# A change to a kernel

A Trainium2 kernel in raw Bass. Each change is traced through the code before it is run; then its result is given, and at the end why.

## The inputs

From the reference program:

~~~python
D_MODEL = 1024
BATCH = 1
SEQ = 256
DEPTH = 2
N_EVEN = (DEPTH + 1) // 2
N_ODD = DEPTH // 2
DN_ALPHA = (2.0 * DEPTH) ** 0.25
DN_BETA = (8.0 * DEPTH) ** -0.25
LN_EPS = 1e-5
NEG = -1e30
Q_BLOCK = 128
GM_WIDTH = D_MODEL // 2
GM_GROUPS = 4
GM_GROUP_DIM = GM_WIDTH // GM_GROUPS
GM_CHUNK = 128
MLA_HEADS = 8
MLA_NOPE = 64
MLA_ROPE = 32
MLA_V = 64
MLA_Q_RANK = D_MODEL // 4
MLA_KV_RANK = D_MODEL // 8
ROPE_BASE = 10000.0
AB_IN = 2 * GM_WIDTH + MLA_Q_RANK + MLA_KV_RANK + MLA_ROPE
AB_MIX = GM_WIDTH + MLA_HEADS * MLA_V
AB_SPLITS = (GM_WIDTH, 2 * GM_WIDTH, 2 * GM_WIDTH + MLA_Q_RANK,
             2 * GM_WIDTH + MLA_Q_RANK + MLA_KV_RANK)
NSA_HEADS = 16
NSA_GROUPS = 2
NSA_HPG = NSA_HEADS // NSA_GROUPS
NSA_DH = 64
NSA_CMP_LEN = 32
NSA_CMP_STRIDE = 16
NSA_CMP_HIDDEN = 256
NSA_SEL_LEN = 64
NSA_TOPK = 8
NSA_SEL_QBLOCK = 64
NSA_WINDOW = 512
NSA_BRANCHES = 3
NSA_KV = NSA_GROUPS * NSA_DH
C_MIX = NSA_HEADS * NSA_DH
NSA_FORCE = 1e4
MOE_GROUPS = 4
TOP_K = 2
def setup_inputs(seed=0):
    out = dict(first_inputs(seed))
    for name, value in second_inputs(seed + 1).items():
        if name != "x":
            out[name + "_2"] = value
    return out
def setup_inputs(seed=0):
    import zlib
    import numpy as np
    out = dict(_drawn_inputs(seed))
    spreads = {}
    factors = {'ab_gm_ln_b': 3.218,
     'ab_mla_q_norm': 4.335,
     'c_gate_b': 2.726,
     'mlstm_b_i_2': 45.608,
     'mlstm_norm_w_2': 3.019,
     'norm_xattn_w_2': 8.0,
     'norm_mem_w_2': 3.113,
     'norm_final_w_2': 8.411}
    for name, (base, spread) in spreads.items():
        noise = np.random.default_rng([zlib.crc32(name.encode()), seed]).standard_normal(out[name].shape)
        drawn = base * np.exp(spread * noise) if base else spread * noise
        out[name] = __import__('jax').numpy.asarray(drawn.astype(out[name].dtype))
    for name, factor in factors.items():
        out[name] = (out[name] * factor).astype(out[name].dtype)
    return out
~~~

## The kernel

This version passes the check below. Parts that the changes do not touch are left out, as marked.

~~~python
import math
from contextlib import ExitStack
import numpy as np
import concourse.bass as bass
from concourse import mybir
F32 = mybir.dt.float32
F32R = mybir.dt.float32r
I32 = mybir.dt.int32
U32 = mybir.dt.uint32
ALU = mybir.AluOpType
ACT = mybir.ActivationFunctionType
AX_X = mybir.AxisListType.X
P = 128
TOK = 256
TT = TOK // P
# ... lines 16 to 19 left out
HIGHS = 3
NEG = -1e30
DEPTH = 2
DN_ALPHA = (2.0 * DEPTH) ** 0.25
LN_EPS = 1e-5
RMS_EPS = 1e-6
class Signal:
    def __init__(self, sem):
        self.sem, self.count, self.base = sem, 0, 0
    def up(self, n=1):
        self.count += n
        return self.sem, n
    def at(self, n):
        assert n > 0
        return self.sem, self.base + n
    def now(self):
        return self.sem, self.count
# ... lines 37 to 40 left out
        self.spare, self.highs = core.sb_twice("weights_high", [P, HIGHS, SLOT])
# ... lines 42 to 54 left out
    def next(self, src, split=False):
# ... lines 56 to 67 left out
class Tile:
# ... lines 69 to 74 left out
    def round_high(self, act):
# ... lines 76 to 78 left out
        self.ring.nc.scalar.activation(self.high, self.whole, ACT.Copy).then_inc(self.ring.high_ready, 1)
# ... lines 80 to 82 left out
    def wait(self, pe):
# ... lines 84 to 94 left out
class Core:
# ... lines 96 to 102 left out
    def sb(self, name, shape, dt=F32, ctx=None):
# ... lines 104 to 106 left out
    def sb_twice(self, name, shape, ctx=None):
# ... lines 108 to 114 left out
    def sig(self, name):
        if name not in self.signals:
            self.signals[name] = Signal(self.new_sem(name))
        return self.signals[name]
    def link(self, eng, ins):
        name = {self.nc.vector: "dve", self.nc.scalar: "act", self.nc.gpsimd: "pool"}[eng]
        s = self.sig(f"{name}_step")
        ins.then_inc(*s.up())
        eng.wait_ge(*s.now())
    def dve(self, ins):
        self.link(self.nc.vector, ins)
# ... lines 126 to 129 left out
    def join(self, pool=True):
# ... lines 131 to 134 left out
        def _(pe):
            pe.drain().then_inc(*s.up())
            pe.wait_ge(s.sem, total)
        @self.block.scalar
        def _(act):
            act.drain().then_inc(*s.up())
            act.wait_ge(s.sem, total)
        @self.block.vector
        def _(dve):
            dve.drain().then_inc(*s.up())
            dve.wait_ge(s.sem, total)
        if pool:
            @self.block.gpsimd
            def _(pool):
                pool.drain().then_inc(*s.up())
                pool.wait_ge(s.sem, total)
        for x in self.signals.values():
            x.base = x.count
def constants(c):
    nc = c.nc
    c.ident = c.sb("ident", [P, P])
# ... lines 156 to 162 left out
    c.recip = c.sb("recip", [P, 8])
# ... lines 164 to 173 left out
    c.psum = c.ctx.enter_context(nc.psum_tensor("psum", [P, 8, 512], F32))
    x_landed = c.sig("params_landed")
    @c.block.gpsimd
    def _(pool):
        nc.gpsimd.memset(c.ident[:, :], 0.0)
        nc.gpsimd.memset(c.tri01[:, :], 1.0)
        nc.gpsimd.memset(c.ones[:, :], 1.0)
        c.pool(nc.gpsimd.memset(c.mask[:, :], 0.0))
        pool.drain()
        nc.gpsimd.affine_select(out=c.ident[:, :], in_=c.ident[:, :], compare_op=ALU.not_equal, fill=1.0,
                                base=0, pattern=[[-1, P]], channel_multiplier=1)
        nc.gpsimd.affine_select(out=c.tri01[:, :], in_=c.tri01[:, :], compare_op=ALU.is_ge, fill=0.0,
# ... lines 186 to 194 stand in the diff
    landed = c.sig(name)
    @c.block.gpsimd
    def _(pool):
        for dst, src in items:
            pool.dma_start(dst, src, allow_slow_non_contiguous=True).then_inc(*landed.up(16))
def load_params(c, items):
    landed = c.sig("params_landed")
    @c.block.scalar
    def _(act):
        for dst, src in items:
            act.dma_start(dst, src, allow_slow_non_contiguous=True).then_inc(*landed.up(16))
# ... lines 206 to 212 stand in the diff
    high = c.sig("turned_high")
    @c.block.tensor
    def _(pe):
# ... lines 216 to 231 stand in the diff
                continue
            if len(dst.shape) == 3:
                src = src.rearrange("p (a b) -> p a b", a=dst.shape[1])
            eng.wait_ge(*turned.at(g + 1))
            copy(dst, src).then_inc(*copied[name].up())
    @c.block.scalar
    def _(act):
        copies(act, "act", lambda d, s: nc.scalar.activation(d, s, ACT.Copy))
    @c.block.vector
    def _(dve):
        copies(dve, "dve", nc.vector.tensor_copy)
    if join:
        c.join()
def split_copy(c, name, eng, dst, src, ready, high, done):
    hi, lo = dst
    if name == "act":
        eng.wait_ge(*ready)
        c.nc.scalar.activation(hi, src, ACT.Copy).then_inc(*high.up())
    else:
        done_now = done.up()
        eng.wait_ge(high.sem, high.base + done.count - done.base)
        c.nc.vector.tensor_tensor(lo, src, hi.bitcast(F32), ALU.subtract).then_inc(*done_now)
def rows_to_columns(c, src, dst, n, join=True):
# ... lines 255 to 258 left out
    groups = []
    for k in range(0, n, 2):
        kk = min(2, n - k)
        ins = [src[:, t, j * P:(j + 1) * P] for j in range(k, k + kk) for t in range(TT)]
        groups.append((ins, dst[:, k:k + kk, :].rearrange("p k t -> p (k t)"), "dve" if k % 4 else "act"))
    transpose_stage(c, groups, join)
def norm_stage(c, items, join=True, done=None):
# ... lines 266 to 287 left out
    def _(act):
        for j, it in enumerate(items):
            n = it["src"].shape[1]
            act.wait_ge(*have_stats.at(j + 1))
            nc.scalar.activation(c.rstd[:, j, 0:n, :], c.var[:, j, 0:n, :], ACT.Sqrt).then_inc(*have_rstd.up())
# ... lines 293 to 329 left out
    def _(act):
        if landed is not None:
            act.wait_ge(*landed)
        for t in range(TT):
            junk = c.psum[:, 4 * j + 2 * t:4 * j + 2 * t + 2, :].rearrange("p a b -> p (a b)")
            nc.scalar.activation(junk, src[:, t, :], ACT.Square, accum_out=c.stats[:, j, t, 0:1])
        act.drain().then_inc(*summed.up())
    @c.block.vector
    def _(dve):
        if landed is not None:
            dve.wait_ge(*landed)
        for t in range(TT):
            nc.vector.tensor_tensor(y[:, t, :], src[:, t, :], gain, ALU.mult)
        dve.wait_ge(*summed.now())
        nc.vector.tensor_scalar(var, ss, 1.0 / D, RMS_EPS, ALU.mult, ALU.add).then_inc(*rooted.up())
    @c.block.scalar
    def _(act):
        act.wait_ge(*rooted.now())
        nc.scalar.activation(r, var, ACT.Sqrt).then_inc(*rooted.up())
    @c.block.vector
    def _(dve):
        dve.wait_ge(*rooted.now())
        inverse_root(c, r, var, c.newton[:, 0:TT, :])
        for t in range(TT):
            nc.vector.tensor_scalar(c.diag[:, j, t, :], c.ident[:, :], c.rstd[:, j, t, :], None, ALU.mult)
        dve.drain().then_inc(*ready.up())
def rms_columns(c, parts, join=True):
    nc = c.nc
    turned, high, done = c.sig("rms_turned"), c.sig("rms_high"), c.sig("rms_split")
    groups = [(j, y, dst, k, t) for j, y, dst in parts for k in (0, 4) for t in range(TT)]
    bank = lambda g: 4 * groups[g][0] + g % 4
    @c.block.tensor
    def _(pe):
        for g, (j, y, dst, k0, t) in enumerate(groups):
            pe.wait_ge(*c.sig(f"rms_diagonal_{j}").now())
            for i in range(4):
                last = nc.tensor.matmul(c.psum[:, bank(g), i * P:(i + 1) * P], y[:, t, (k0 + i) * P:(k0 + i + 1) * P],
                                        c.diag[:, j, t, :], start=True, stop=True)
            last.then_inc(*turned.up())
    def copies(eng, which, copy):
        for g, (j, y, dst, k0, t) in enumerate(groups):
# ... lines 371 to 374 left out
            elif g % 2 == which:
                eng.wait_ge(*turned.at(g + 1))
                copy(at(dst), result)
    @c.block.scalar
    def _(act):
        copies(act, 0, lambda d, s: nc.scalar.activation(d, s, ACT.Copy))
    @c.block.vector
    def _(dve):
        copies(dve, 1, nc.vector.tensor_copy)
# ... lines 384 to 387 left out
        self.xT, self.w, self.n0, self.width, self.who, self.take = xT, w, n0, width, who, take
# ... lines 389 to 393 left out
        src = k_tiles(self.w)[:, :, self.n0:self.n0 + self.width]
# ... lines 395 to 398 left out
class Rows(Job):
    def multiply(self, c, pe, pair):
        for i, tile in enumerate(self.tiles):
            tile.wait(pe)
# ... lines 403 to 416 left out
class RowsLater(Rows):
    def __init__(self, xT, w, n0, width, who, take, ready):
        super().__init__(xT, w, n0, width, who, take)
        self.columns_ready = ready
    def multiply(self, c, pe, pair):
        pe.wait_ge(*self.columns_ready())
        super().multiply(c, pe, pair)
class Cols(Job):
    def multiply(self, c, pe, pair):
        tile, = self.tiles
        tile.wait(pe)
# ... lines 428 to 442 left out
        self.fill, self.who, self.take, self.tiles = fill, who, take, []
# ... lines 444 to 452 left out
        self.src, self.who, self.take, self.tiles = src, who, take, None
# ... lines 454 to 467 left out
        self.who, self.run = who, run
def split(eng, name, tiles):
    for tile in tiles:
        if tile.s is not None and name not in tile.split_by:
            tile.round_high(eng) if name == "act" else tile.leave_low(eng)
            tile.split_by.add(name)
def claim(c, jobs):
    jobs = [x for x in jobs if not isinstance(x, Step)]
# ... lines 476 to 480 left out
    def _(act):
        split(act, "act", tiles)
    @c.block.vector
    def _(dve):
        split(dve, "dve", tiles)
def projection(c, jobs, join=True, then=None):
    taken = {"act": c.sig("results_taken_act"), "dve": c.sig("results_taken_dve")}
    order, jobs = jobs, [x for x in jobs if not isinstance(x, Step)]
# ... lines 489 to 491 left out
    def _(pe):
        for j, job in enumerate(jobs):
            if j >= 4:
                w0 = jobs[j - 4].who
                pe.wait_ge(*taken[w0].at(sum(x.who == w0 for x in jobs[:j - 3])))
            job.multiply(c, pe, j % 4)
# ... lines 498 to 510 left out
    def _(act):
        takes(act, "act")
    @c.block.vector
    def _(dve):
        takes(dve, "dve")
# ... lines 516 to 519 left out
def attention(c, batches, n, dv, q, k, v, out, scale, bias, paired=True, causal=True, gated=None, join=True, ahead=(), weight=None, then=None, between={}, third=None):
# ... lines 521 to 528 left out
    probs, turned, copied = c.sig("probs_ready"), c.sig("probs_turned"), c.sig("turned_probs_copied")
# ... lines 530 to 533 left out
    groups, of_unit = [], []
    for u, (j, h) in enumerate(units):
        blocks = [(i, s) for i in range(4) for s in range(kts[j])]
# ... lines 537 to 543 left out
    def _(pe):
# ... lines 545 to 553 left out
        def turn(g):
            u, blocks = groups[g]
            pe.wait_ge(*probs.at(g + 1))
            if g >= 2:
                pe.wait_ge(*copied.at(g - 1))
# ... lines 559 to 561 left out
            last.then_inc(*turned.up())
        def pv(g):
            u, blocks = groups[g]
            j, h = units[u]
            t, b = batches[j]
            pe.wait_ge(*copied.at(g + 1))
# ... lines 568 to 587 left out
    def _(act):
# ... lines 589 to 602 left out
        for u in range(len(units)):
            mine = of_unit[u]
            more = len(of_unit[u + 1]) if gated is None and u + 1 < len(units) else 0
            for x, g in enumerate(mine):
                act.wait_ge(*turned.at(g + 1))
                if g >= PTS:
                    act.wait_ge(*pv_group.at(g - PTS + 1))
                nc.scalar.activation(PT[g % PTS], c.psum[:, 4 + g % 2, :], ACT.Copy).then_inc(*copied.up())
# ... lines 611 to 615 left out
    def _(dve):
# ... lines 617 to 642 left out
        def prepare(u):
# ... lines 644 to 646 left out
            if u >= 4:
                dve.wait_ge(*turned.at(last_group[u - 4]))
# ... lines 649 to 657 left out
            elif gated is not None:
                nc.vector.scalar_tensor_tensor(dst, sc, scale, gated[0](t, nk), ALU.mult, ALU.mult).then_inc(*scaled.up())
# ... lines 660 to 686 left out
GM_W, GM_G = 512, 4
MLA_H, MLA_NOPE, MLA_ROPE, MLA_V = 8, 64, 32, 64
MLA_QK = MLA_NOPE + MLA_ROPE
MLA_QR, MLA_KVR = 256, 128
# ... lines 691 to 701 left out
def post_norm(c, columns=True):
# ... lines 703 to 705 left out
    def _(dve):
        dve.wait_ge(*landed)
    norm_stage(c, [dict(src=c.x[:, :, :], dst=c.x[:, :, :], kind="ln", eps=LN_EPS, gain=c.gain[:, :],
                        bias=c.bias[:, :])], join=False, done=done)
    if columns:
        transpose_stage(c, [([c.x[:, t, (k + i) * P:(k + i + 1) * P] for i in range(4)], c.xT[:, k:k + 4, t * P:(t + 1) * P],
                             "dve" if k else "act") for t in range(TT) for k in (0, 4)],
                        join=False, before=lambda g: done.at(g // 2 + 1))
# ... lines 714 to 725 left out
def ab_mixer(c, cat, ctx, ahead):
    nc, arg = c.nc, c.arg
# ... lines 728 to 732 left out
    lowT = sb("lowT", [P, (MLA_QR + MLA_KVR) // P, TOK])
    gm_g, gm_b = sb("gm_g", [P, GM_W]), sb("gm_b", [P, GM_W])
    low_g = sb("low_g", [P, MLA_QR + MLA_KVR])
    bs = sb("bs", [P, GM_G])
# ... lines 737 to 740 left out
    wsT = sb("wsT", [P, GM_G, P])
    qrow, krow = sb("qrow", [P, TT, MLA_H, MLA_QK]), sb("krow", [P, TT, MLA_H, MLA_QK])
    vrow = sb("vrow", [P, TT, MLA_H * MLA_V + MLA_V])
    qT, kT = c.spare_x, c.xT
    tmp = [sb(f"rot{i}", [P, MLA_H * half]) for i in range(4)]
# ... lines 746 to 750 left out
    w_in = arg["ab_w_in"][0]
    qf = qrow[:, :, :, :].rearrange("p t h d -> p t (h d)")
    kr = low[:, :, MLA_QR + MLA_KVR:]
    parts = ((0, MLA_QR), (MLA_QR, MLA_QR + MLA_KVR))
# ... lines 755 to 761 stand in the diff
    c1 = 6.28125
    c2 = float(np.float32(round((two_pi - c1) * 2 ** 20) / 2 ** 20))
    c3 = float(np.float32(two_pi - c1 - c2))
    big = float(1.5 * 2 ** 23)
    pi_low = float(np.nextafter(np.float32(math.pi), np.float32(0)))
    @c.block.vector
    def _(dve):
        for i in range(half):
            f = float(np.exp(np.float32(-math.log(ROPE_BASE)) * np.float32(i) / np.float32(half), dtype=np.float32))
            nc.vector.memset(freq[:, i:i + 1], f)
        nc.vector.memset(vrow[:, :, MLA_H * MLA_V:], 0.0)
        dve.drain()
# ... lines 774 to 784 left out
    def make_angles(dve):
# ... lines 786 to 801 left out
        nc.vector.tensor_scalar(both, both, pi_low, -pi_low, ALU.min, ALU.max).then_inc(*angles.up())
    def make_trig(act):
        act.wait_ge(*angles.at(1))
        nc.scalar.activation(trig[:, :, :, :], ang[:, :, :, :], ACT.Sin).then_inc(*trig_ready.up())
# ... lines 806 to 820 left out
    def v_stats(dve):
        dve.wait_ge(*taken_act.at(1))
# ... lines 823 to 841 left out
    def rotate_key(dve):
        dve.wait_ge(*trig_ready.at(1))
        for t in range(TT):
            rope(c, (kr[:, t, 0:half], kr[:, t, half:]), trig[:, 1, t, :], trig[:, 0, t, :], [x[:, 0:half] for x in tmp], None)
            dve.drain()
            nc.vector.tensor_copy(krow[:, t, :, MLA_NOPE:], kr[:, t, :].unsqueeze(1).broadcast_to([P, MLA_H, MLA_ROPE]))
    def rotate_queries(dve):
        dve.wait_ge(*taken_act.at(5))
        for t in range(TT):
            cos, sin = (trig[:, i, t, :].unsqueeze(1).broadcast_to([P, MLA_H, half]) for i in (1, 0))
# ... lines 852 to 857 stand in the diff
            if t == 0:
                c.dve(last)
        return last
    def mix(pe, banks):
        pe.wait_ge(*v_normed.at(1))
        pe.wait_ge(*taken_dve.at(2))
        for t in range(TT):
            for g in range(GM_G):
                last = nc.tensor.matmul(banks[:, t, g * P:(g + 1) * P], wsT[:, g, :], v[:, t, g * P:(g + 1) * P],
                                        start=True, stop=True)
        return last
    def gate(r):
        nc.vector.wait_ge(*taken_act.at(3))
        for t in range(TT):
# ... lines 872 to 879 stand in the diff
        Rows(c.xs, w_in, 1024, 416, "dve", lambda r: nc.vector.tensor_copy(low[:, :, :], r)),
        Step("dve", low_stats), Step("act", low_root), Step("dve", make_angles), Step("dve", low_finish),
        Rows(c.xs, w_in, 512, 512, "act", lambda r: nc.scalar.activation(v[:, :, :], r, ACT.Gelu_apprx_tanh)),
        Own(turn_low, "act", lambda r: nc.scalar.activation(lowT[:, :, :].rearrange("p k t -> p (k t)"),
                                                            r.rearrange("p a n -> p (a n)")[:, 0:3 * TOK], ACT.Copy)),
        Step("dve", v_stats), Step("act", v_root), Step("act", make_trig),
        Spatial(arg["ab_gm_ws"][0].rearrange("g t s -> t g s"), "dve", lambda r: nc.vector.tensor_tensor(
# ... lines 887 to 904 stand in the diff
              out=lambda t, b: cat[:, t, GM_W:].rearrange("p (h d) -> p h d", h=MLA_H),
              scale=MLA_QK ** -0.5, bias=causal_bias(c), paired=False)
NSA_H, NSA_G, NSA_D = 16, 2, 64
NSA_HPG = NSA_H // NSA_G
CMP_LEN, CMP_STRIDE, CMP_HID = 32, 16, 256
# ... lines 910 to 913 left out
def nsa_mixer(c, cat, ctx, ahead):
    nc, arg = c.nc, c.arg
    sb = lambda name, shape, dt=F32: c.sb("c_" + name, shape, dt, ctx)
    qT = sb("qT", [P, NSA_H // 2, TOK])
# ... lines 918 to 920 left out
    block_rows = sb("blocks", [P, CMP_LEN * at_j + P])
    blocks = block_rows[:, 0:CMP_LEN * at_j].rearrange("p (i j g n) -> p i j g n", i=2, j=CMP_LEN // 2, g=NSA_G)
# ... lines 923 to 965 left out
    at = lambda i: C_MIX + i * NSA_KV
# ... lines 967 to 1001 left out
    projection(c, [
        Step("act", lambda act: nc.scalar.activation(c.xh[:, :, :], c.xT[:, :, :], ACT.Copy).then_inc(*high.up())),
# ... lines 1004 to 1040 left out
    def _(act):
        act.wait_ge(c.ring.used, c.cmp_tile)
        nc.scalar.activation(hid[:, :, :], c.psum[:, 0:2, 0:NSA_G * NCMP], ACT.Gelu_apprx_tanh)
        for m in range(2):
            nc.scalar.activation(hid_stack[:, m].rearrange("p g (h n) -> p g h n", n=NCMP),
                                 c.psum[:, 2 + m, 0:NSA_G * NCMP].rearrange("p (g n) -> p g n", g=NSA_G).unsqueeze(2).broadcast_to(
                                     [P, NSA_G, NSA_HPG, NCMP]), ACT.Gelu_apprx_tanh)
        act.drain().then_inc(*squashed.up())
        act.wait_ge(*built.at(3))
        nc.scalar.activation(gates[:, :, :], gates[:, :, :], ACT.Sigmoid)
    scored, softened, keyed = c.sig("cmp_scores"), c.sig("cmp_probs"), c.sig("cmp_keys")
    exped, in_exp = c.sig("cmp_exp"), c.sig("cmp_centred")
    turned, copied, out_ready, valued = c.sig("cmp_turned"), c.sig("cmp_copied"), c.sig("cmp_out"), c.sig("cmp_values")
    taken_act, taken_dve = c.sig("cmp_taken_act"), c.sig("cmp_taken_dve")
# ... lines 1055 to 1068 left out
    def _(pe):
        pe.wait_ge(*keyed.at(1))
        for t in range(TT):
            for p in range(NSA_H // 2):
                last = nc.tensor.matmul(c.psum[:, t, 2 * p * NCMP:2 * p * NCMP + P], qT[:, p, t * P:(t + 1) * P],
                                        kc[:, 2 * p // NSA_HPG, :], start=True, stop=True)
            last.then_inc(*scored.up())
# ... lines 1076 to 1094 left out
    def _(act):
        act.wait_ge(*in_exp.at(1))
        nc.scalar.activation(sc[:, :, :, :], sc[:, :, :, :], ACT.Exp).then_inc(*exped.up())
    @c.block.tensor
    def _(pe):
        for t in range(TT):
# ... lines 1101 to 1104 left out
            last.then_inc(*turned.up())
        pe.wait_ge(*valued.at(1))
        for t in range(TT):
            pe.wait_ge(*copied.at(t + 1))
# ... lines 1109 to 1112 left out
    def _(act):
        for t in range(TT):
            act.wait_ge(*out_ready.at(2 * t + 1))
            nc.scalar.activation(oc[:, t, 0:512], c.psum[:, 2 * t, :], ACT.Copy).then_inc(*taken_act.up())
    @c.block.vector
    def _(dve):
        for t in range(TT):
            dve.wait_ge(*turned.at(t + 1))
            nc.vector.tensor_copy(pcT[:, t].rearrange("p g q -> p (g q)"), c.psum[0:stack, 4 + t, 0:TOK]).then_inc(*copied.up())
        for t in range(TT):
            dve.wait_ge(*out_ready.at(2 * t + 2))
            nc.vector.tensor_copy(oc[:, t, 512:], c.psum[:, 2 * t + 1, :]).then_inc(*taken_dve.up())
# ... lines 1125 to 1128 left out
        at = (branch + 1) * 16 + g * 8 + 4 * h
# ... lines 1130 to 1132 left out
        at = slice(g * 512 + h * 256, g * 512 + (h + 1) * 256)
# ... lines 1134 to 1293 left out
    def _(pe):
        pe.wait_ge(*c.sig("router_params_landed").now())
        pe.wait_ge(*c.sig("router_padded").now())
        for t in range(TT):
            for k in range(KD):
                last = nc.tensor.matmul(c.psum[:, t, 0:P], c.xT[:, k, t * P:(t + 1) * P], wr[:, k, :],
                                        start=(k == 0), stop=(k == KD - 1))
        last.then_inc(*ready.up())
    @c.block.vector
    def _(dve):
        dve.wait_ge(*c.sig("router_params_landed").now())
        dve.wait_ge(*ready.at(1))
        if again is not None:
            m = again.shape[2]
            nc.vector.tensor_tensor(again, c.psum[:, 0:TT, 0:m], br[:, 0:m].unsqueeze(1).broadcast_to([P, TT, m]), ALU.add)
        c.dve(nc.vector.tensor_tensor(logits, c.psum[:, 0:TT, 0:n], br.unsqueeze(1).broadcast_to([P, TT, n]), ALU.add))
class SplitExpert:
# ... lines 1311 to 1324 left out
        self.window_low, self.turned = c.sig("window_low_ready"), c.sig("hidden_turned")
# ... lines 1326 to 1331 left out
    def count(self, n):
# ... lines 1333 to 1340 left out
    def up(self, j):
        return self.gate(j) + 1
# ... lines 1343 to 1348 left out
    def tensor(self, pe, i, wait_written, spare):
        c, nc, chunks = self.c, self.c.nc, self.chunks
        psum = c.psum
# ... lines 1352 to 1358 left out
        def turn(j):
# ... lines 1360 to 1364 left out
            last.then_inc(self.turned.sem, 2)
        def third(j, between=None):
# ... lines 1367 to 1378 left out
            last.then_inc(c.ring.used, 1 + (spare if j == chunks - 1 else 0))
# ... lines 1380 to 1401 left out
    def high(self, act, q, i):
        ring = self.c.ring
        self.landed(act, self.p0 + q, i)
        before = q - HIGHS if q >= HIGHS else q - HIGHS + 3 * self.chunks - self.per
        act.wait_ge(ring.used, self.per * i + (self.p0 + before + 1))
        self.c.nc.scalar.activation(ring.high(self.s0 + q, 1, SLOT), ring.view(self.p0 + q, 1, SLOT), ACT.Copy).then_inc(ring.high_ready, 1)
# ... lines 1408 to 1414 left out
        last = self.chunks - 1
# ... lines 1416 to 1431 left out
    def window_high(self, act, i, o):
        if i > 0:
            self.used(act, self.p0 + self.up(self.chunks - 1), i - 1)
        self.c.nc.scalar.activation(self.xh, self.xg[:, :, bass.ds(o, P)], ACT.Copy).then_inc(self.windowed.sem, 1)
    def window_rest(self, dve, i, o):
        dve.wait_ge(*self.nth(self.windowed, 1, i, 1))
        self.c.nc.vector.tensor_tensor(self.xl, self.xg[:, :, bass.ds(o, P)], self.xh.bitcast(F32), ALU.subtract).then_inc(self.window_low.sem, 1)
    def hidden_columns(self, j):
        return self.c.psum[:, 6 + j % 2, 0:2 * P].rearrange("p (m s) -> p m s", m=2)
    def scalar(self, act, i, gate_squashed, next_window):
# ... lines 1442 to 1445 left out
        def part(j):
            act.wait_ge(*self.half(self.turned, 2 * j + 1, i))
            nc.scalar.activation(self.hh[:, j % 2], self.hidden_columns(j), ACT.Copy).then_inc(self.hidden_high.sem, 2)
        self.order(lambda q: self.high(act, q, i), squash, part,
                   lambda q: next_window and self.high(act, q, i + 1))
        if next_window:
            next_window()
        act.wait_ge(*self.half(self.half_made, 2 * self.chunks - 1, i))
        nc.scalar.activation(self.rows[:, 0:512], c.psum[:, 4, :], ACT.Copy).then_inc(self.rows_act.sem, 1)
        if next_window:
            self.high(act, self.up(0), i + 1)
    def vector(self, dve, i, o, hidden_ready, gate_squashed, written, next_window):
        c, nc = self.c, self.c.nc
        def combine(j):
            self.used(dve, self.p0 + self.up(j), i)
            dve.wait_ge(*self.half(gate_squashed, 2 * j + 1, i))
            nc.vector.tensor_tensor(self.hidden[:, j % 2, 0, :], self.squashed[:, j % 2, 0, :], c.psum[:, 2 + j % 2, 0:CH], ALU.mult).then_inc(hidden_ready.sem, 2)
        def part(j):
            dve.wait_ge(*self.half(self.hidden_high, 2 * j + 1, i))
# ... lines 1465 to 1474 stand in the diff
                              c.psum[:, 6:8, :].rearrange("p b (k s) -> p (b k) s", k=4)).then_inc(written.sem, 1)
    def wide_tensor(self, pe, i, xw, spare):
        c, nc = self.c, self.c.nc
        psum = c.psum
        pe.drain().then_inc(self.rows_turned.sem, 1)
        with pe.Fori(0, 2 * self.chunks) as h:
# ... lines 1481 to 1484 left out
            last.then_inc(self.turned.sem, 1)
# ... lines 1486 to 1490 left out
    def wide_scalar(self, act, i, o, xw, written, hidden_ready, gate_squashed, next_window, spare):
# ... lines 1492 to 1497 left out
        for j in range(chunks):
# ... lines 1499 to 1502 left out
            for m in range(2):
# ... lines 1504 to 1510 left out
                if m == 1:
                    act.drain().then_inc(ring.used, 2 if j == 0 else 3 if j < chunks - 1 else 4 + spare)
                act.wait_ge(*self.half(self.turned, h, i))
# ... lines 1514 to 1548 left out
class SmallExperts:
    W = 64
    def __init__(self, c, p0, n, unroll, xg, outT, twice, tiles, landed, used, cnt, off):
        self.c, self.p0, self.n, self.unroll, self.xg, self.outT, self.twice = c, p0, n, unroll, xg, outT, twice
# ... lines 1553 to 1557 left out
        self.wide_x = c.S[:, 1, :, :]
# ... lines 1559 to 1561 left out
        spare = c.spare_x[:, :, :].rearrange("p k t -> p (k t)")
        self.hidden = spare[:, 0:512].rearrange("p (b m s) -> p b m s", b=2, m=2)
        self.squashed = spare[:, 512:640].rearrange("p (m s) -> p m s", m=2)
        self.primed = spare[:, 640:642]
        self.wide_squashed = spare[:, 1024:1536].rearrange("p (m t) -> p m t", m=2)
        self.windowed, self.window_low = c.sig("small_window_high"), c.sig("small_window_low")
        self.gate_made, self.rows_taken, self.turned = c.sig("small_gate_made"), c.sig("small_rows_taken"), c.sig("small_turned")
# ... lines 1569 to 1573 left out
    def count(self):
# ... lines 1575 to 1578 left out
    def of(self, signal, x, i, part=None):
        each = self.each[signal]
        return signal.sem, each * self.unroll * i + (self.base[signal] + each * x + (each if part is None else part))
# ... lines 1582 to 1584 left out
    def load_count(self, eng, x, i):
        return eng.value_load(self.cnt[0:1, bass.ds(x + self.unroll * i, 1)], min_val=0, max_val=TOK)
    def by_width(self, eng, x, i, small, wide, count=None):
        if count is None:
            count = self.load_count(eng, x, i)
        with eng.If(count < self.W + 1):
            small()
        with eng.Else():
            wide()
    def offset(self, eng, x, i):
        return eng.value_load(self.off[0:1, bass.ds(x + self.unroll * i, 1)], min_val=0, max_val=SLOTS)
    def wait_split(self, eng, x, a, i):
        eng.wait_ge(self.c.ring.split_ready, 2 * self.unroll * i + (self.s0 + 2 * x + a + 1))
    def products(self, x, a):
        psum, (high, low) = self.c.psum, self.parts(x, a)
# ... lines 1600 to 1613 left out
    def turn(self, pe, x):
        nc, psum = self.c.nc, self.c.psum
# ... lines 1616 to 1618 left out
        blocks = self.rows[:, x % 2, :].rearrange("s (a f m) -> s a m f", a=2, m=2)
# ... lines 1620 to 1623 left out
        last.then_inc(self.turned.sem, 1)
    def third(self, pe, x):
        nc, psum = self.c.nc, self.c.psum
# ... lines 1627 to 1637 left out
        nc, psum = self.c.nc, self.c.psum
# ... lines 1639 to 1649 left out
        nc, psum = self.c.nc, self.c.psum
# ... lines 1651 to 1660 left out
    def tensor(self, pe):
        following = None
        for x in range(-1, self.n):
            count = following
# ... lines 1665 to 1673 left out
    def high(self, act, x, a, i):
# ... lines 1675 to 1685 left out
        self.c.nc.scalar.activation(ring.high(s, 1, SLOT), ring.view(self.gate_tile(x) + a, 1, SLOT), ACT.Copy).then_inc(ring.high_ready, 1)
# ... lines 1687 to 1691 left out
    def scalar_step(self, act, x, i):
# ... lines 1693 to 1715 left out
        if x + 3 < n:
# ... lines 1717 to 1721 left out
            nc.scalar.activation(self.x[:, (x + 3) % 2, :, 0:self.W], self.xg[:, :, bass.ds(o, self.W)],
                                 ACT.Copy).then_inc(self.windowed.sem, 1)
    def vector_step(self, dve, x, i):
        c, nc, n = self.c, self.c.nc, self.n
        def write(y):
            o = self.offset(dve, y, i)
            def small():
                self.used(dve, self.down_tile(y), i)
                made = c.psum[:, 4 + 2 * (y % 2):6 + 2 * (y % 2), :].rearrange("p b (k s) -> p (b k) s", k=4)
                nc.vector.tensor_copy(self.outT[:, :, bass.ds(o, self.W)], made[:, :, 0:self.W]).then_inc(self.written.sem, 1)
# ... lines 1732 to 1749 left out
        if 0 <= x + 1 < n:
            self.by_width(dve, x + 1, i, lambda: dve.drain().then_inc(self.wide_dve.sem, 2), wide_combine)
# ... lines 1752 to 1765 left out
    def steps(self, eng, step, after_first=None):
# ... lines 1767 to 1783 left out
    def vector_end(self, dve):
# ... lines 1785 to 1787 left out
        def small():
            self.used(dve, self.down_tile(n - 1), 0)
            c.nc.vector.tensor_copy(self.outT[:, :, bass.ds(o, self.W)], made[:, :, 0:self.W]).then_inc(self.written.sem, 1)
# ... lines 1791 to 1795 left out
def split_rows(c, rows):
# ... lines 1797 to 1800 left out
    def _(act):
        nc.scalar.activation(high, rows, ACT.Copy).then_inc(*rounded.up())
    @c.block.vector
    def _(dve):
        dve.wait_ge(*rounded.now())
        nc.vector.tensor_tensor(low, rows, high.bitcast(F32), ALU.subtract).then_inc(*c.sig("rows_split").up())
    return high, low
def sparse_experts(c, n, chunks, unroll, narrow, rows, oh, pw, gate, up, down, outT, alpha, ctx, params=(), meanwhile=None):
# ... lines 1809 to 1819 left out
    cnt_i, off_i = sb("cnt_i", [1, n], I32), sb("off_i", [1, n], I32)
# ... lines 1821 to 1841 left out
    def _(pool):
        c.pool(nc.gpsimd.iota(iota_i, pattern=[[1, SLOTS]], base=0, channel_multiplier=0))
        nc.gpsimd.tensor_copy(iota, iota_i).then_inc(*iotas.up())
        nc.gpsimd.memset(xg[:, :, SLOTS:], 0.0)
# ... lines 1846 to 1906 left out
    spare = per - 3 * chunks
# ... lines 1908 to 1923 left out
    turn_loads = [16 * sum(1 for t in real if t % RING == q and t < p0 + per * unroll) for q in range(RING)]
# ... lines 1925 to 1929 left out
    def landed(pe, tile, i):
        q = tile % RING
        sem, count = full(tile)
        pe.wait_ge(sem, turn_loads[q] * i + count)
    def used(eng, tile, i):
# ... lines 1935 to 1945 stand in the diff
            body(TOK)
    def offset(eng, x, i):
        return eng.value_load(off_i[0:1, bass.ds(x + unroll * i, 1)], min_val=0, max_val=SLOTS)
    if ahead:
        small = SmallExperts(c, p0, n, unroll, xg, outT, twice[:, :], (gate_tile, down_tile), landed, used, cnt_i, off_i)
    else:
        way = SplitExpert(c, p0, per, chunks, xg, squashed, hidden, outT, landed, used)
    def first_high(act, a):
        small.high(act, 0, a, 0) if ahead else way.high(act, a, 0)
    def first_low(dve, a):
        small.low(dve, 0, a, 0) if ahead else way.low(dve, a, 0)
    @c.block.scalar
    def _(act):
        act.wait_ge(*spread_turned.now())
        nc.scalar.activation(spread[:, 0:2, :].rearrange("p s t -> p (s t)"), c.psum[:, 6, :], ACT.Copy).then_inc(spread_act.sem, 1)
        first_high(act, 0)
        for k in (1, 3, 4, 5, 7):
            act.wait_ge(*gathered.at(k + 1))
            nc.scalar.activation(xg[:, k, 0:SLOTS], c.psum[:, k, :], ACT.Copy)
            if k == 1:
                first_high(act, 1)
    @c.block.vector
    def _(dve):
        dve.wait_ge(*spread_turned.now())
        nc.vector.tensor_copy(spread[:, 2:4, :].rearrange("p s t -> p (s t)"), c.psum[:, 7, :]).then_inc(spread_dve.sem, 1)
        for k in (0, 2, 6):
            dve.wait_ge(*gathered.at(k + 1))
            nc.vector.tensor_copy(xg[:, k, 0:SLOTS], c.psum[:, k, :])
            if k < 6:
                first_low(dve, k // 2)
    c.join()
    @c.block.tensor
    def _(pe):
        pe.wait_ge(*weighed.now())
        for s in range(SLOTS // P):
            ss = slice(s * P, (s + 1) * P)
            for t in range(TT):
                last = nc.tensor.matmul(c.psum[:, 7, s:s + 1], GW[:, t, ss], c.ones[:, 0:1], start=(t == 0), stop=(t == TT - 1))
        last.then_inc(*slots_summed.up())
# ... lines 1985 to 1989 left out
        def _(pe):
            small.tensor(pe)
        @c.block.scalar
        def _(act):
            small.scalar(act)
        @c.block.vector
        def _(dve):
            small.vector(dve, take_slot_weights)
    def split_streams():
# ... lines 1999 to 2008 stand in the diff
            way.window_high(act, 0, o)
            for e in range(n):
                here, o = o, offset(act, 0, e + 1) if e + 1 < n else None
                following = None if o is None else (lambda: way.window_high(act, e + 1, o))
                by_width(act, 0, e, lambda w: way.scalar(act, e, gate_squashed, following) if w == narrow
                         else way.wide_scalar(act, e, here, wide_x, written, hidden_ready, gate_squashed, following, spare))
        @c.block.vector
        def _(dve):
# ... lines 2017 to 2020 left out
            way.window_rest(dve, 0, o)
            take_slot_weights(dve)
            for e in range(n):
                here, o = o, offset(dve, 0, e + 1) if e + 1 < n else None
                following = None if o is None else (lambda: way.window_rest(dve, e + 1, o))
                by_width(dve, 0, e, lambda w: (way.vector if w == narrow else way.wide_vector)(
# ... lines 2027 to 2070 left out
    def _(act):
        for g in range(2 * (SLOTS // P)):
            s, h = g // 2, g % 2
            act.wait_ge(*slots_turned.at(g + 1))
            nc.scalar.activation(rows_high[:, s, h, :], c.psum[:, 4 + g % 4, :], ACT.Copy, scale=slot_w[:, s:s + 1]).then_inc(*slots_high.up())
# ... lines 2076 to 2089 left out
    arg = c.arg
# ... lines 2091 to 2097 left out
    def _(pool):
        c.nc.gpsimd.memset(wr[:, :, n:], 0.0).then_inc(*c.sig("router_padded").up())
# ... lines 2100 to 2117 left out
    def _(pool):
        nc.gpsimd.iota(iota_i[:, :], pattern=[[1, 8]], base=0, channel_multiplier=0).then_inc(*iotas.up())
    @c.block.vector
    def _(dve):
        nc.vector.memset(g8[:, :, :], -3e38)
        dve.wait_ge(*iotas.now())
        nc.vector.tensor_copy(iota[:, :], iota_i[:, :])
        dve.drain()
# ... lines 2126 to 2160 left out
    def _(act):
        act.wait_ge(*c.sig("router_centred").at(1))
        nc.scalar.activation(eg[:, :, :], eg[:, :, :], ACT.Exp)
        nc.scalar.activation(behind[:, :, :], behind[:, :, :], ACT.Exp)
        act.drain().then_inc(*exped.up())
# ... lines 2166 to 2178 left out
    nc, arg = c.nc, c.arg
# ... lines 2180 to 2189 left out
ML_H, ML_D, FX_H, FX_D = 4, 64, 8, 64
# ... lines 2191 to 2199 left out
def hybrid_claims(c, layer):
# ... lines 2201 to 2203 left out
    jobs = [Job(c.xs, w, n0, width, None, None) for n0, width in spans]
    return jobs, claim(c, jobs)
def adopt(jobs, claims):
    jobs = [x for x in jobs if isinstance(x, Job)]
# ... lines 2208 to 2211 left out
    arg = c.arg
    sb = lambda name, shape, dt=F32: c.sb(f"h{layer}_" + name, shape, dt, ctx)
    NT = 2 * ML_W // P
    flat, at = c.S[:, :, :, :].rearrange("p a b t -> p (a b t)"), 0
# ... lines 2216 to 2244 left out
def hybrid_mixer(c, layer, cat, buffers, claims, ahead):
    nc, arg = c.nc, c.arg
# ... lines 2247 to 2260 left out
    taken_act = c.sig("results_taken_act")
# ... lines 2262 to 2355 left out
    jobs = [
# ... lines 2357 to 2371 left out
    c.join(pool=False)
    @c.block.gpsimd
    def _(pool):
        pool.wait_ge(*c.sig("rms_turned").now())
# ... lines 2376 to 2378 left out
    def _(pool):
        nc.gpsimd.memset(qk_in[:, :, 0:pad], 0.0)
        nc.gpsimd.memset(cf_in[:, :, 0:cpad], 0.0)
        nc.gpsimd.memset(fv[:, :, FX_W:], 0.0)
        pool.drain().then_inc(*padded.up())
    projection(c, jobs, join=False)
# ... lines 2385 to 2395 left out
    def _(act):
        nc.scalar.activation(og, og, ACT.Sigmoid)
    attention(c, [(t, 0) for t in range(TT)], ML_H, ML_D, ahead=ahead(),
# ... lines 2399 to 2402 left out
              gated=(lambda t, nk: decay(dm, ML_H, t), lambda t: floor[:, t, :]))
    hybrid_tail(c, cat, cf, vo, norm_w, ln_w, ln_b)
def hybrid_tail(c, cat, cf, vo, norm_w, ln_w, ln_b):
    nc = c.nc
    hm, og = vo[:, :, 0:ML_W], vo[:, :, ML_W:]
    heads = lambda x: x.rearrange("p t (h d) -> p t h d", d=ML_D)
# ... lines 2409 to 2412 left out
    turned, squared, summed, rooted = c.sig("conv_turned"), c.sig("heads_squared"), c.sig("variances_ready"), c.sig("variance_roots")
# ... lines 2414 to 2480 left out
XA_H, XA_D = 4, 128
XA_W = XA_H * XA_D
def cross_attention(c, layer, before, after):
    nc, arg = c.nc, c.arg
    with ExitStack() as ctx:
# ... lines 2486 to 2488 left out
        qT, kT, v = sb("qT", [P, XA_H, TOK]), sb("kT", [P, XA_H, TOK]), sb("v", [P, TT, XA_W])
# ... lines 2490 to 2493 left out
        jobs = [Cols(c.xs, wq, 0, 256, "act", cp(qT[:, 0:2, :])), Cols(c.xs, wq, 256, 256, "dve", dcp(qT[:, 2:4, :])),
# ... lines 2495 to 2498 left out
        projection(c, before, then=lambda: claim(c, jobs))
# ... lines 2500 to 2505 left out
        jobs = residual_jobs(c, oT, arg["xattn_w_o_2"][layer], 1.0)
# ... lines 2507 to 2512 left out
        projection(c, jobs, then=after)
# ... lines 2514 to 2519 left out
    arg = c.arg
# ... lines 2521 to 2529 left out
    nc, arg = c.nc, c.arg
# ... lines 2531 to 2544 left out
        def _(dve):
            for t in range(TT):
                nc.vector.tensor_scalar(rows[:, t, :], c.scaled[:, t, :], c.rstd[:, 0, t, :], None, ALU.mult)
        @c.block.gpsimd
        def _(pool):
            nc.gpsimd.memset(zero[:, :], 0.0)
            nc.gpsimd.memset(wr[:, :, EXP2:], 0.0).then_inc(*c.sig("router_padded").up())
            nc.gpsimd.iota(iota_i[:, :], pattern=[[1, 8]], base=0, channel_multiplier=0)
        c.join()
        @c.block.vector
        def _(dve):
            nc.vector.tensor_copy(iota[:, :], iota_i[:, :])
            dve.drain()
# ... lines 2558 to 2581 left out
        def _(act):
            act.wait_ge(*c.sig("router_centred").at(1))
            nc.scalar.activation(e1[:, :, :], e1[:, :, :], ACT.Exp).then_inc(*exped.up())
# ... lines 2585 to 2590 left out
def load_weights(c):
    ring = c.ring
    @c.block.sync
    def _(sp):
# ... lines 2595 to 2599 left out
        for entry in ring.plan:
# ... lines 2601 to 2604 left out
            if entry[0] == "experts":
                _, p0, n, chunks, unroll, turns, per, gate, up, down = entry
# ... lines 2607 to 2650 left out
def build(nc, arg, out):
    with ExitStack() as ctx:
        c = Core(nc, ctx)
        c.arg = arg
        c.ring = WeightRing(c)
        c.block = ctx.enter_context(nc.Block(no_gpsimd_drain=True))
        constants(c)
        rows_to_columns(c, c.x, c.xs, KD, join=False)
        def stages():
            for layer, mixer in enumerate((ab_mixer, nsa_mixer)):
                with ExitStack() as m:
                    cat = c.sb(f"cat{layer}", [P, TT, D], ctx=m)
                    jobs = residual_jobs(c, c.xs, arg[("ab_w_o", "c_w_o")[layer]][0], DN_ALPHA)
# ... lines 2664 to 2672 left out
                def claim_hybrid():
                    jobs, tiles = hybrid_claims(c, 0)
# ... lines 2675 to 2679 left out
            for layer in range(DEPTH):
                with ExitStack() as m:
# ... lines 2682 to 2689 left out
                    jobs = residual_jobs(c, c.xs, arg["w_out_2"][layer], 1.0)
# ... lines 2691 to 2707 left out
        def _(dve):
            nc.vector.tensor_scalar(res[:, 0, :], res[:, 0, :], c.rstd[:, 0, 0, :], None, ALU.mult).then_inc(*scaled.up())
        @c.block.scalar
        def _(act):
            act.wait_ge(*c.sig("rms_diagonal_0").now())
            c.act(nc.scalar.activation(res[:, 1, :], res[:, 1, :], ACT.Copy, scale=c.rstd[:, 0, 1, :]))
            act.dma_start(out_rows[:, 1, :], res[:, 1, :]).then_inc(*stored.up(16))
            act.wait_ge(*scaled.at(1))
            act.dma_start(out_rows[:, 0, :], res[:, 0, :]).then_inc(*stored.up(16))
            act.wait_ge(*stored.now())
        load_weights(c)
_OUTS = [((1, TOK, D), "float32")]
def kernel(**inputs):
# ... lines 2721 to 2725 left out
    arrays, arg = {}, {}
# ... lines 2727 to 2729 left out
        arg[name] = nc.dram_tensor(f"in_{name}_dram", a.shape, _mybir.dt.from_np(a.dtype), kind="ExternalInput").ap()
    shape, dtype = _OUTS[0]
# ... lines 2732 to 2735 left out
~~~

## The check

Each version is built for the chip and then run in the instruction-level simulator with its race detector on. The run must end, and the outputs must be finite and agree with the reference within bounds. A version can fail by a data race, a semaphore race, a deadlock, NaN or inf, wrong values, a read of memory that it has not written, or a refusal by the build. The simulator fills memory that was never written with NaN and refuses most reads of bytes that still belong to an earlier tile.

## Change 1, to the kernel above

~~~diff
--- before.py
+++ after.py
@@ -186,9 +186,15 @@
                                 base=0, pattern=[[1, P]], channel_multiplier=-1)
         nc.gpsimd.affine_select(out=c.mask[:, :], in_=c.mask[:, :], compare_op=ALU.is_ge, fill=NEG,
                                 base=P, pattern=[[-1, TOK]], channel_multiplier=1)
+    primed = c.sig("first_word_ready")
+    @c.block.vector
+    def _(dve):
+        nc.vector.memset(c.recip[:, 0:1], 0.0).then_inc(*primed.up())
     @c.block.scalar
     def _(act):
         act.dma_start(c.x[:, :, :], c.arg["x"][0].rearrange("(t p) d -> p t d", p=P)).then_inc(*x_landed.up(16))
+        act.wait_ge(*primed.now())
+        nc.scalar.activation(c.recip[:, 0:1], c.recip[:, 0:1], ACT.Copy)
         act.wait_ge(*x_landed.now())
     c.join()
 def load_ahead(c, name, items):
@@ -206,7 +212,7 @@
         act.wait_ge(*landed.now())
 def bcast(v, n=P):
     return v.partition_broadcast(n)
-def transpose_stage(c, groups, join=True, before=None):
+def transpose_stage(c, groups, join=True, before=None, first_bank=0, needs=None):
     nc = c.nc
     turned, copied = c.sig("blocks_turned"), {"act": c.sig("turned_copied_act"), "dve": c.sig("turned_copied_dve"),
                                               "both": c.sig("turned_split")}
@@ -216,16 +222,18 @@
         for g, (ins, dst, who) in enumerate(groups):
             if before is not None:
                 pe.wait_ge(*before(g))
+            for wait in needs[g] if needs else ():
+                pe.wait_ge(*wait)
             if g >= 8:
                 w0 = groups[g - 8][2]
                 pe.wait_ge(*copied[w0].at(sum(x[2] == w0 for x in groups[:g - 7])))
             for i, a in enumerate(ins):
-                last = nc.tensor.transpose(c.psum[0:a.shape[1], g % 8, i * P:(i + 1) * P], a, c.ident[:, :])
+                last = nc.tensor.transpose(c.psum[0:a.shape[1], (g + first_bank) % 8, i * P:(i + 1) * P], a, c.ident[:, :])
             last.then_inc(*turned.up())
     def copies(eng, name, copy):
         for g, (ins, dst, who) in enumerate(groups):
             w = ins[0].shape[1]
-            src = c.psum[0:w, g % 8, 0:len(ins) * P]
+            src = c.psum[0:w, (g + first_bank) % 8, 0:len(ins) * P]
             if who == "both":
                 split_copy(c, name, eng, dst, src.rearrange("p (a b) -> p a b", a=dst[0].shape[1]), turned.at(g + 1), high, copied[who])
             if who != name:
@@ -755,7 +763,7 @@
     low_var, low_rstd = c.var[:, 1:3, 0:TT, :], c.rstd[:, 1:3, 0:TT, :]
     v_var, v_rstd = c.var[:, 0, 0:TT, :], c.rstd[:, 0, 0:TT, :]
     taken_act, taken_dve = c.sig("results_taken_act"), c.sig("results_taken_dve")
-    angles, trig_ready = c.sig("angles_ready"), c.sig("trig_ready")
+    angles, trig_ready, queries_rotated = c.sig("angles_ready"), c.sig("trig_ready"), c.sig("queries_rotated")
     low_summed, low_rooted, low_normed = c.sig("low_variances"), c.sig("low_roots"), c.sig("low_rows_normed")
     v_summed, v_rooted, v_normed = c.sig("spatial_variances"), c.sig("spatial_roots"), c.sig("spatial_rows_normed")
     two_pi = 2 * math.pi
@@ -852,6 +860,7 @@
             q = qrow[:, t, :, MLA_NOPE:]
             rope(c, (q[:, :, 0:half], q[:, :, half:]), cos, sin,
                  [x[:, :].rearrange("p (h d) -> p h d", h=MLA_H) for x in tmp], None)
+        dve.drain().then_inc(*queries_rotated.up())
     def keep_keys(r):
         for t in range(TT):
             last = nc.vector.tensor_copy(krow[:, t, :, 0:MLA_NOPE], r[:, t, :].rearrange("p (h d) -> p h d", h=MLA_H))
@@ -872,8 +881,6 @@
             for g in range(GM_G):
                 s = slice(g * P, (g + 1) * P)
                 last = nc.vector.scalar_tensor_tensor(cat[:, t, s], r[:, t, s], bs[:, g:g + 1], u[:, t, s], ALU.add, ALU.mult)
-                if t * GM_G + g < TT * GM_G - 1:
-                    c.dve(last)
         return last
     low_turned = lambda: taken_act.at(2)
     jobs = [
@@ -887,18 +894,19 @@
             wsT[:, :, :], r[:, 0, :].rearrange("p (g t) -> p g t", g=GM_G), c.tri01[:, :].unsqueeze(1).broadcast_to([P, GM_G, P]), ALU.mult)),
         Step("dve", v_finish), Step("dve", rotate_key),
         Rows(c.xs, w_in, 0, 512, "act", lambda r: nc.scalar.activation(u[:, :, :], r, ACT.Gelu_apprx_tanh)),
+        RowsLater(lowT[:, 2:3, :], arg["ab_mla_w_uk"][0], 0, 512, "dve", keep_keys, low_turned),
         RowsLater(lowT[:, 0:2, :], arg["ab_mla_w_uq"][0], 0, 512, "act", lambda r: nc.scalar.activation(qf[:, :, 0:512], r, ACT.Copy), low_turned),
         RowsLater(lowT[:, 0:2, :], arg["ab_mla_w_uq"][0], 512, 256, "act", lambda r: nc.scalar.activation(qf[:, :, 512:768], r, ACT.Copy), low_turned),
-        RowsLater(lowT[:, 2:3, :], arg["ab_mla_w_uk"][0], 0, 512, "dve", keep_keys, low_turned),
+        RowsLater(lowT[:, 2:3, :], arg["ab_mla_w_uv"][0], 0, 512, "act", lambda r: nc.scalar.activation(vrow[:, :, 0:MLA_H * MLA_V], r, ACT.Copy), low_turned),
         Step("dve", rotate_queries),
-        RowsLater(lowT[:, 2:3, :], arg["ab_mla_w_uv"][0], 0, 512, "act", lambda r: nc.scalar.activation(vrow[:, :, 0:MLA_H * MLA_V], r, ACT.Copy), low_turned),
         Own(mix, "dve", gate)]
     split_ahead(c, claim(c, [x for x in jobs if isinstance(x, (Job, Spatial))]))
-    c.join()
-    projection(c, jobs)
+    projection(c, jobs, join=False)
+    keys_kept, queries_kept, values_kept, gated = taken_dve.at(3), taken_act.at(5), taken_act.at(6), taken_dve.at(4)
+    needs = [(keys_kept, queries_kept)] + [()] * 3 + [(queries_rotated.at(1), values_kept), (), (gated,), ()]
     transpose_stage(c, [([row[:, t, h, :] for h in (2 * g, 2 * g + 1) for t in range(TT)],
-                         colT[0:MLA_QK, 2 * g:2 * g + 2, :].rearrange("p h t -> p (h t)"), who)
-                        for row, colT, who in ((qrow, qT, "act"), (krow, kT, "dve")) for g in range(MLA_H // 2)])
+                         colT[0:MLA_QK, 2 * g:2 * g + 2, :].rearrange("p h t -> p (h t)"), "act" if g % 2 else "dve")
+                        for row, colT in ((krow, kT), (qrow, qT)) for g in range(MLA_H // 2)], first_bank=4, needs=needs)
     attention(c, [(t, 0) for t in range(TT)], MLA_H, MLA_V, ahead=ahead(),
               q=lambda t, b, i: qT[0:MLA_QK, i, t * P:(t + 1) * P], k=lambda b, i, nk: kT[0:MLA_QK, i, 0:nk],
               v=lambda b, i, s: vrow[:, s, i * MLA_V:i * MLA_V + P],
@@ -1465,10 +1473,11 @@
             nc.vector.tensor_tensor(self.hl[:, j % 2], self.hidden_columns(j), self.hh[:, j % 2].bitcast(F32), ALU.subtract).then_inc(self.hidden_low.sem, 2)
         self.order(lambda q: self.low(dve, q, i), combine, part,
                    lambda q: next_window and self.low(dve, q, i + 1))
+        if next_window:
+            next_window()
         self.used(dve, self.p0 + self.down(self.chunks - 1), i)
         nc.vector.tensor_copy(self.rows[:, 512:], c.psum[:, 5, :]).then_inc(self.rows_dve.sem, 1)
         if next_window:
-            next_window()
             self.low(dve, self.up(0), i + 1)
         dve.wait_ge(*self.nth(self.rows_turned, 1, i, 1))
         nc.vector.tensor_copy(self.outT[:, :, bass.ds(o, P)],
@@ -1935,11 +1944,9 @@
         eng.wait_ge(ring.used, (per * unroll) * i + (tile + 1))
     def nth(signal, k, i, step):
         return signal.sem, step * i + (signal.base + 1 + k)
-    def load_count(eng, e):
-        return eng.value_load(cnt_i[0:1, bass.ds(e, 1)], min_val=0, max_val=TOK)
-    def by_width(eng, x, i, body, count=None):
-        if count is None:
-            count = load_count(eng, x + unroll * i)
+    def by_width(eng, x, i, body):
+        e = x + unroll * i
+        count = eng.value_load(cnt_i[0:1, bass.ds(e, 1)], min_val=0, max_val=TOK)
         with eng.If(count < narrow + 1):
             body(narrow)
         with eng.Else():
@@ -1999,10 +2006,9 @@
         wide_x = xw[:, 0, :, :]
         @c.block.tensor
         def _(pe):
-            counts = [load_count(pe, e) for e in range(n)]
             for e in range(n):
                 by_width(pe, 0, e, lambda w: way.tensor(pe, e, lambda: pe.wait_ge(*nth(written, e, 0, 0)), spare) if w == narrow
-                         else way.wide_tensor(pe, e, wide_x, spare), counts[e])
+                         else way.wide_tensor(pe, e, wide_x, spare))
         @c.block.scalar
         def _(act):
             o = offset(act, 0, 0)
~~~

### Trace

1. Hunks in order.
 - Constants: a DVE memset of `c.recip[:, 0:1]` signals `first_word_ready`, and ACT copies that word in place.
 - `transpose_stage`: gains `first_bank` and `needs`; the bank becomes `(g + first_bank) % 8`.
 - `ab_mixer`: adds the signal `queries_rotated`, raised by a DVE drain at the end of `rotate_queries`.
 - `gate`: `c.dve(last)` goes from between the eight writes of `cat`.
 - Job list: the key job moves ahead of the two query jobs, and the value job moves ahead of the rotate step.
 - `c.join()` before the projection goes; the projection gets `join=False`; the transposes use `first_bank=4` and `needs`, keys first.
 - `SplitExpert.vector`: `next_window()` moves above the wait for the down tile.
 - `by_width`: loads its count itself; the PE's preloaded `counts` go.

2. `recip`: `nc.vector.memset(...).then_inc(*primed.up())` runs first in the trace, so `primed.now()` is 1. ACT waits for 1, then copies. The memset writes all 128 partitions of the word, and the Copy has a legal SBUF input and output. The join ending `constants` drains both engines, so later readers of `recip` are ordered.

3. Job numbers, Steps excluded: 0 low, 1 v, 2 turn_low, 3 spatial, 4 u, 5 uk, 6 uq first half, 7 uq second half, 8 uv, 9 mix. ACT takes 1, 2, 4, 6, 7, 8, giving v=1, turn_low=2, u=3, uq=4 and 5, uv=6. DVE takes 0, 3, 5, 9, giving 1 to 4. Hence `taken_dve.at(3)` is the keys, `taken_act.at(5)` the queries, `taken_act.at(6)` the values and `taken_dve.at(4)` the gate. The waits inside `gate` (3), `mix` (2 on DVE) and `rotate_queries` (5) still name the right events.

4. Do the new transpose banks meet unread results? Pairs are `j % 4`: job 6 in pair 2, 7 in 3, 8 in 0, 9 in 1. If a pair is two adjacent banks (the slicing line is left out), groups 0 to 3 use banks 4 to 7 after the queries are taken, groups 4 and 5 use banks 0 and 1 after the values, and groups 6 and 7 use 2 and 3 after the gate. The list has 1+3+4 entries, eight positions for eight groups. The bank assignment is consistent.

5. Do `krow` and `qrow` have their writers ordered? Group 0 waits for `keys_kept`; DVE ran `rotate_key` before `keep_keys`, with `if t == 0: c.dve(last)` in the latter. Groups 4 to 7 read `qrow` behind `queries_rotated.at(1)`, raised by a drain, which covers every rotation. The query drain holds firmly. The final rotated-key copy has no drain of its own printed before the keys' increment; in-order execution behind it and the link `c.dve(last)` in `keep_keys` are visible.

6. `gate`: the eight instructions write disjoint slices `cat[:, t, s]` and read `r`, `bs` and `u`. None reads another's output, so the removed link carries no value. The increment rests on the last of eight, in a strict FIFO queue, with no value dependence inside.

7. What went with the removed `c.join()`? It held four engines until all had drained, and then ran `x.base = x.count` for every signal. `build` calls `rows_to_columns(c, c.x, c.xs, KD, join=False)` immediately before the mixer, so this join was the printed one between those transposes and the first projection. Any other join in the omitted mixer lines cannot be seen; none is printed.

8. What orders the `c.xs` copies with job 0? `rows_to_columns` uses four groups of transposes into banks 0 to 3, copied out by ACT and DVE into `c.xs`. Job 0 is a plain `Rows(c.xs, w_in, 1024, 416, ...)`, whose `multiply` begins with `tile.wait(pe)`, a wait on the weight tiles. The wait `if j >= 4` does not apply to job 0. It reads `c.xs` and writes pair 0, banks still being emptied by those copies. No printed wait that the PE reaches before job 0 names `turned_copied_act`, `turned_copied_dve` or `turned_split`. The weight splits do follow the copies on ACT and DVE, so the wait on them may give an indirect order; `tile.wait` itself is left out. This is a possible race, to be joined with the next place.

9. What of the bases? `blocks_turned` counts 4 after `rows_to_columns` (k = 0, 2, 4, 6), with base 0 from its creation. The mixer's `transpose_stage` waits with `turned.at(g + 1)`, which is base + n. Formerly two joins had moved the base to 4, so group 0 waited for 5. Now nothing printed moves it: group 0's copy waits for 1, group 1 for 2, group 2 for 3 and group 3 for 4, all met already. Group 4 waits for 5, which is raised by group 0.

10. Following the copies: after its last take, ACT reaches group 1's copy and its wait for 2 passes at once. It reads PSUM bank 5 while the PE has not finished, or even begun, the transpose into it; `needs[0]` holds the PE until the keys and queries are taken. DVE reads bank 4 for group 0 straight after the gate, and the PE's write there has no order with that read. Group 4's copy reads bank 0 as soon as group 0 has turned. Every copy runs four groups early, so PE writes and ACT/DVE reads of one bank and quadrant are unordered. The Trainium skill's PSUM page says such an overlap is not arbitrated and is a collision. The early copies would also put stale projection data in `kT` and `qT`, so values suffer too.

11. `next_window()` earlier: `window_rest` writes `xl` for expert i+1 after waiting on `windowed`, which ACT raises after `self.used(act, self.p0 + self.up(self.chunks - 1), i - 1)`, with the index advanced, so the PE has finished the last up product of the current expert. ACT's own window step precedes its rows copy and waits for nothing from the moved DVE line. No cycle is visible.

12. `by_width`: the count comes from `cnt_i[0:1, bass.ds(e, 1)]` on the calling engine, as the ACT and DVE callers already had it. The printed callers pass no count any more. Closed.

13. Weighing: the experts, the `recip` word and the bank table hold. The removed join leaves the first matmul's reads of `c.xs` without a printed direct wait, and leaves `blocks_turned` at base 0 with value 4, so the first transposed copies run unordered with the PE's writes. The second leaves unordered accesses that a race detector should meet before outputs are compared; stale values would follow. The forecast is a data race, with a hidden join in the omitted mixer lines the chief reason for doubt.

Verdict before the run: it fails with a data race (chance of passing: 17 in 100).

### Result

The version read memory that it had not written, or went out of bounds.

~~~text
RuntimeError: Attempt to read data for psum tensor psum (id: 1) accessed memory that's partially uninitialized
~~~

## Trying a fix

Steps 9 and 10 found it: `blocks_turned` keeps base 0, so copies read tensor `psum` before their transposes; likely the unwritten part is in bank 7, whose job 7 is 256 wide. The repair must move the base and, by step 8, order `c.xs`; the removed `c.join()` supplies both.

~~~diff
--- before.py
+++ after.py
@@ -902,4 +902,5 @@
         Own(mix, "dve", gate)]
     split_ahead(c, claim(c, [x for x in jobs if isinstance(x, (Job, Spatial))]))
+    c.join()
     projection(c, jobs, join=False)
     keys_kept, queries_kept, values_kept, gated = taken_dve.at(3), taken_act.at(5), taken_act.at(6), taken_dve.at(4)
~~~

The join sets the base of `blocks_turned` to 4, so the copy of group g waits for 5 + g, its own transposes. It also orders the `c.xs` copies before job 0. The later join stays removed and `needs` still orders the overlap. The remaining risk is a race hidden so far: the eight unlinked writes in `gate`, or the last copy in `rotate_key`, rest on in-order execution behind one increment. Chance of passing: 80 in 100.

The patched version passed the check.

The pass shows that putting back this one `c.join()` is enough. It does not show that all of its order was needed: "must" is too strong for `c.xs`, which step 8 calls "a possible race". It is too strong for the base as well, since waits on a separate signal would count rightly without a join. The patch cures the fault but gives up the overlap across that join. A narrower repair of the early waits would give these transposes a signal of their own, passed to `transpose_stage` by the caller, so that the waits count from 0. Without the join, the order between the `rows_to_columns` copies and job 0, on `c.xs` and on the banks, would rest on the left-out lines of `tile.wait`. The patched version was not run on a chip.

## Why change 1 failed

The rule is in the code: `at` returns `self.base + n`, and in the printed lines only `c.join()` runs `x.base = x.count`. When two stages use one signal and the second counts its own increments from 1 with `at(n)`, it needs a join between them, a signal of its own, or waits that add the earlier increments. Before the change, the join in front of the projection and the one that closed it both stood between the two uses of `blocks_turned`.

On a chip (not run) the waits would pass early too, copying stale PSUM into `kT`. The Trainium skill's PSUM page adds that two engines on one bank and quadrant at once collide. Harm, not just a checker's objection.

The trace in hindsight. Step 10 went straight to "unordered" and "stale projection data" without asking whether the banks had been filled at all. The job list shows `RowsLater(lowT[:, 0:2, :], arg["ab_mla_w_uq"][0], 512, 256, "act", ...)`, pair 3 by step 4's own count, against a copy of `0:len(ins) * P`, 512 columns. The early ACT read can come before the PE's write, so the simulator's check on reads of unwritten memory can object before a race pair exists; step 13 ranked race first without that. The message names only the tensor `psum`, and the slicing of the pairs is left out, so bank 7 remains an inference; that the waits pass early does not depend on it.

Step 8's suspicion about `c.xs` is no demonstrated fault: the patched version puts the join back, so its pass does not tell whether the waits on the weight tiles would order those copies alone.

To carry over. When a join is removed between two uses of one named signal, recompute base and count for each `at(n)`. If a wait passes early, check what was written into the full width it reads before choosing between race and unwritten memory.
